# A change to a kernel

A Trainium2 kernel in Tile. Each change is traced through the code before it is run; then its result is given, and at the end why.

## The inputs

From the reference program:

~~~python
D_MODEL = 1024
BATCH = 1
SEQ = 256
DEPTH = 1
D_MIX = D_MODEL
D_A = D_MIX // 2
D_B = D_MIX - D_A
HEAD_CH = 64
N_HEADS_A = D_A // HEAD_CH
N_HEADS_B = D_B // HEAD_CH
CONV_A_WIDTH = 3
CONV_B_WIDTH = 31
D_IN = 3 * D_A + 2 * D_B
N_GROUPS = 4
EXPERTS_PER_GROUP = 8
N_EXPERTS = N_GROUPS * EXPERTS_PER_GROUP
TOP_K_IN_GROUP = 2
D_EXPERT = D_MODEL // 2
EPS = 1e-6
kernel_name = "hybrid_shortconv_conformer_hmoe_encoder"
_drawn_inputs = setup_inputs
def setup_inputs(seed: int = 0) -> dict:
    key = jax.random.key(seed)
    ks = jax.random.split(key, 20)
    f32 = jnp.float32
    nrm = lambda k, shape, scale: jax.random.normal(k, shape, f32) * scale
    L = DEPTH
    return {
        "x": jax.random.normal(ks[0], (BATCH, SEQ, D_MODEL), f32),
        "norm_mix_g": 1.0 + nrm(ks[1], (L, D_MODEL), 0.02),
        "w_in": nrm(ks[2], (L, D_MODEL, D_IN), D_MODEL ** -0.5),
        "conv_a_w": nrm(ks[3], (L, CONV_A_WIDTH, D_A), CONV_A_WIDTH ** -0.5),
        "conv_b_w": nrm(ks[4], (L, CONV_B_WIDTH, D_B), CONV_B_WIDTH ** -0.5),
        "conv_b_bias": nrm(ks[5], (L, D_B), 0.02),
        "ln_b_g": 1.0 + nrm(ks[6], (L, D_B), 0.02),
        "ln_b_b": nrm(ks[7], (L, D_B), 0.02),
        "beta_a": 1.0 + nrm(ks[8], (L, D_A), 0.02),
        "beta_b": 1.0 + nrm(ks[9], (L, D_B), 0.02),
        "w_out": nrm(ks[10], (L, D_MIX, D_MODEL), D_MIX ** -0.5),
        "norm_ffn_g": 1.0 + nrm(ks[11], (L, D_MODEL), 0.02),
        "w_route_group": nrm(ks[12], (L, D_MODEL, N_GROUPS), D_MODEL ** -0.5),
        "b_route_group": nrm(ks[13], (L, N_GROUPS), 0.01),
        "w_route_expert": nrm(ks[14], (L, D_MODEL, N_EXPERTS), D_MODEL ** -0.5),
        "b_route_expert": nrm(ks[15], (L, N_EXPERTS), 0.01),
        "w1": nrm(ks[16], (L, N_EXPERTS, D_MODEL, D_EXPERT), D_MODEL ** -0.5),
        "w3": nrm(ks[17], (L, N_EXPERTS, D_MODEL, D_EXPERT), D_MODEL ** -0.5),
        "w2": nrm(ks[18], (L, N_EXPERTS, D_EXPERT, D_MODEL), D_EXPERT ** -0.5),
        "norm_final_g": 1.0 + nrm(ks[19], (D_MODEL,), 0.02),
    }
def setup_inputs(seed=0):
    import zlib
    import numpy as np
    out = dict(_drawn_inputs(seed))
    spreads = {}
    factors = {'ln_b_g': 3.265,
     'ln_b_b': 3.61,
     'beta_a': 3.465,
     'beta_b': 3.23,
     'norm_ffn_g': 2.863,
     'b_route_group': 8.0,
     'b_route_expert': 4.232,
     'norm_final_g': 2.838}
    for name, (base, spread) in spreads.items():
        noise = np.random.default_rng([zlib.crc32(name.encode()), seed]).standard_normal(out[name].shape)
        drawn = base * np.exp(spread * noise) if base else spread * noise
        out[name] = __import__('jax').numpy.asarray(drawn.astype(out[name].dtype))
    for name, factor in factors.items():
        out[name] = (out[name] * factor).astype(out[name].dtype)
    return out
~~~

## The kernel

This version passes the check below.

~~~python
from contextlib import ExitStack
import concourse.bass as bass
import concourse.tile as tile
from concourse import mybir
from concourse.bass import ds
from concourse.masks import make_identity
from concourse._compat import with_exitstack
FT = mybir.dt.float32
FR = mybir.dt.float32r
BF = mybir.dt.bfloat16
I32 = mybir.dt.int32
U32 = mybir.dt.uint32
AF = mybir.ActivationFunctionType
OP = mybir.AluOpType
AX = mybir.AxisListType
PSUM = bass.MemoryType.PSUM
P = 128
T = 256
D = 1024
KD = D // P
CM = 512
NB = CM // P
E_ALL = 32
GRP = 4
EPG = E_ALL // GRP
F = 512
KF = F // P
CAP = 64
EPS = 1e-6
NEG = -1e30
BIG = 1024.0
RING = 22
WA, WB = 3, 31
HALO = (WB - 1) // 2
@with_exitstack
def encoder_kernel(ctx, tc, x, norm_mix_g, w_in, conv_a_w, conv_b_w, conv_b_bias, ln_b_g, ln_b_b,
                   beta_a, beta_b, w_out, norm_ffn_g, w_route_group, b_route_group,
                   w_route_expert, b_route_expert, w1, w3, w2, norm_final_g, out):
    nc = tc.nc
    PE, V, S, G = nc.tensor, nc.vector, nc.scalar, nc.gpsimd
    ring = ctx.enter_context(tc.tile_pool(name="ring", bufs=1))
    cst = ctx.enter_context(tc.tile_pool(name="cst", bufs=1))
    pacc = ctx.enter_context(tc.tile_pool(name="pacc", bufs=1, space=PSUM))
    ps = ctx.enter_context(tc.tile_pool(name="ps", bufs=2, space=PSUM))
    mixctx = ExitStack()
    mx = mixctx.enter_context(tc.tile_pool(name="mx", bufs=1))
    ctx.enter_context(tc.manual_schedule())
    stream = []
    w_in_v = w_in[0].rearrange("(p k) c -> p k c", k=KD)
    COL = {"i": 0, "b": 1, "c": 2, "v": 3, "g": 4}
    for h in range(2):
        for name in "gv":
            c0 = COL[name] * CM + 256 * h
            stream.append((("in", name, h), w_in_v[:, :, c0:c0 + 256]))
    for name in "cib":
        c0 = COL[name] * CM
        for h in range(2):
            stream.append((("in", name, h), w_in_v[:, 4 * h:4 * h + 4, c0:c0 + CM]))
    w_out_v = w_out[0].rearrange("(b p) d -> p b d", p=P)
    for j in range(4):
        stream.append((("out", j), w_out_v[:, 2 * j:2 * j + 2, :]))
    w1_v = w1[0].rearrange("e (p k) f -> e p k f", k=KD)
    w3_v = w3[0].rearrange("e (p k) f -> e p k f", k=KD)
    w2_v = w2[0].rearrange("e (p k) d -> e p k d", k=KF)
    NP = E_ALL // 2
    W = {"w1": (w1_v, 4), "w3": (w3_v, 4), "w2": (w2_v, 2)}
    seq = [(pr, nm) for pr in range(NP) for nm in ("w1", "w3", "w2") if pr < NP - 2 or nm != "w2"]
    for pr, nm in seq:
        wv, n = W[nm]
        for h in range(1 if (pr, nm) == (NP - 1, "w3") else 2):
            for e in (2 * pr, 2 * pr + 1):
                stream.append(((nm, e, h), wv[e][:, n * h:n * (h + 1), :]))
    for q in range(2):
        for e in (E_ALL - 2, E_ALL - 1):
            stream.append((("w3", e, 1 + q), w3_v[e][:, 4 + 2 * q:6 + 2 * q, :], ("w3", e), q * 1024))
    LAST2 = [(NP - 2, [(0, 256), (256, 256), (512, 256), (768, 256)]),
             (NP - 1, [(0, 256), (256, 256), (512, 256), (768, 128), (896, 128)])]
    COLS = LAST2[1][1]
    for i, c in [(0, 0), (1, 0), (0, 1), (1, 1), (0, 2), (0, 3), (1, 2), (1, 3), (1, 4)]:
        pr, (c0, n) = LAST2[i][0], LAST2[i][1][c]
        for e in (2 * pr, 2 * pr + 1):
            stream.append((("w2", e, c), w2_v[e][:, :, c0:c0 + n], ("w2", e, c0 // 512), c0 % 512 * KF))
    tiles, owner = {}, {}
    free = [(0, n) for n in range(RING)]
    order, shared = [1000], {}
    nxt, keep = [0], [0]
    def slot(key, dt=FT, name="wt"):
        free.sort()
        owner[key] = free.pop(0)[1]
        return ring.tile([P, 2048], dt, name=name, tag=f"w{owner[key]}")
    def done(*keys, rank=None):
        for key in keys:
            order[0] += 1
            free.append((rank or order[0], owner.pop(key)))
    def both(*keys):
        return [(w, key) for key in keys for w in ("hi", "lo")]
    def fill(upto=None, spare=None):
        spare = keep[0] if spare is None else spare
        while nxt[0] < (len(stream) if upto is None else upto):
            key, src, *part = stream[nxt[0]]
            own = part[0] if part else key
            if own not in shared:
                if len(free) <= spare:
                    break
                shared[own] = slot(own)
            o = part[1] if part else 0
            tv = shared[own][:, o:o + src.shape[1] * src.shape[2]].rearrange("p (a b) -> p a b", a=src.shape[1])
            nc.sync.dma_start(out=tv, in_=src)
            tiles[key] = tv
            nxt[0] += 1
    NPR = WB + WA + 5
    R_B, R_A, R_BIAS, R_LG, R_LB, R_BA, R_BB = 0, WB, WB + WA, WB + WA + 1, WB + WA + 2, WB + WA + 3, WB + WA + 4
    vb = mx.tile([P, NB, T], FT, name="vb")
    prow = vb.rearrange("p a b -> p (a b)")[0:NPR, 0:CM]
    s1 = slot("s1")
    ub = s1[:, 0:NB * (T + 2 * HALO)].rearrange("p (b t) -> p b t", b=NB)
    n = NB * (T + 2 * HALO)
    uab = [s1[:, n + i * (T + 2):n + (i + 1) * (T + 2)] for i in range(2)]
    rb = s1[:, 2048 - T:]
    s2 = slot("s2").rearrange("p (n t) -> p n t", t=T)
    g1 = cst.tile([P, KD], FT, name="g1")
    S.dma_start(out=g1, in_=norm_mix_g.rearrange("o (p k) -> (o p) k", k=KD))
    S.dma_start(out=prow[0:WB], in_=conv_b_w[0])
    S.dma_start(out=prow[R_A:R_A + WA], in_=conv_a_w[0])
    S.dma_start(out=prow[R_BA:R_BA + 1], in_=beta_a)
    S.dma_start(out=prow[R_BB:R_BB + 1], in_=beta_b)
    x1 = cst.tile([P, 2, D], FT, name="x1")
    xv = x[0].rearrange("(h p) d -> p h d", p=P)
    nc.sync.dma_start(out=x1[:, 0], in_=xv[:, 0])
    nc.sync.dma_start(out=x1[:, 1], in_=xv[:, 1])
    fill(2)
    for r, a in ((R_BIAS, conv_b_bias), (R_LG, ln_b_g), (R_LB, ln_b_b)):
        nc.sync.dma_start(out=prow[r:r + 1], in_=a)
    fill(4)
    epst = cst.tile([P, 1], FT, name="epst")
    V.memset(epst, EPS)
    warm = cst.tile([P, 1], FT, name="warm")
    S.activation(warm, epst, AF.Sqrt)
    ident = cst.tile([P, P], FT, name="ident")
    make_identity(nc, ident)
    NR = 8 + E_ALL
    g2 = cst.tile([P, KD], FT, name="g2")
    g2r = mx.tile([KD, P], FT, name="g2r")
    wr = cst.tile([P, KD, NR], FT, name="wr")
    brow = cst.tile([1, NR], FT, name="brow")
    V.memset(wr[:, :, GRP:8], 0.0)
    V.memset(brow[:, GRP:8], NEG)
    fill(10)
    nc.sync.dma_start(out=g2, in_=norm_ffn_g.rearrange("o (p k) -> (o p) k", k=KD))
    gf8 = cst.tile([KD, P], FT, name="gf8")
    nc.sync.dma_start(out=gf8, in_=norm_final_g.rearrange("(k p) -> k p", k=KD))
    nc.sync.dma_start(out=g2r, in_=norm_ffn_g.rearrange("o (k p) -> (o k) p", k=KD))
    nc.sync.dma_start(out=wr[:, :, 0:GRP], in_=w_route_group[0].rearrange("(k p) r -> p k r", k=KD))
    nc.sync.dma_start(out=wr[:, :, 8:NR], in_=w_route_expert[0].rearrange("(k p) r -> p k r", k=KD))
    nc.sync.dma_start(out=brow[:, 0:GRP], in_=b_route_group)
    nc.sync.dma_start(out=brow[:, 8:NR], in_=b_route_expert)
    fill(12)
    onesd = cst.tile([P, P], FT, name="onesd")
    V.memset(onesd, 1.0 / CM)
    hsel = cst.tile([P, 2], FT, name="hsel")
    V.memset(hsel, 0.0)
    for a in range(2):
        V.memset(hsel[64 * a:64 * a + 64, a:a + 1], 1.0 / 64.0)
    onerow = cst.tile([1, P], FT, name="onerow")
    V.memset(onerow, 1.0)
    ones_bf = cst.tile([P, P], BF, name="ones_bf")
    V.memset(ones_bf, 1.0)
    tri = cst.tile([P, P], BF, name="tri")
    G.memset(tri, 1.0)
    G.affine_select(out=tri, in_=tri, compare_op=OP.is_gt, fill=0.0, base=0,
                    pattern=[[1, P]], channel_multiplier=-1)
    iota = cst.tile([P, CAP], FT, name="iota")
    G.iota(iota, pattern=[[1, CAP]], base=0, channel_multiplier=0, allow_small_or_imprecise_dtypes=True)
    ioe = cst.tile([P, E_ALL], FT, name="ioe")
    G.iota(ioe, pattern=[[1, E_ALL]], base=0, channel_multiplier=0, allow_small_or_imprecise_dtypes=True)
    gid = cst.tile([P, GRP, EPG], FT, name="gid")
    G.iota(gid, pattern=[[1, GRP], [0, EPG]], base=0, channel_multiplier=0,
           allow_small_or_imprecise_dtypes=True)
    def acc_tiles():
        return [[pacc.tile([P, 512], FT, name=f"acc{a}{b}", tag=f"acc{a}{b}") for b in range(2)]
                for a in range(2)]
    ntmp = [0]
    def tmp():
        ntmp[0] += 1
        return s2[:, ntmp[0] % 8]
    hT = mx.tile([P, KD, T], FT, name="hT")
    ca, y, xT = hT[:, 0:NB], hT[:, NB:], hT
    ss = cst.tile([P, 2], FT, name="ss")
    r1 = cst.tile([P, 2], FT, name="r1")
    pt = [t for row in acc_tiles() for t in row]
    prb = ps.tile([P, T], FT, name="prb", tag="mm")
    for _ in range(14):
        PE.transpose(prb[:, 0:P], ident, ident)
    for h in range(2):
        jk = s1[:, 0:D]
        V.scalar_tensor_tensor(jk, x1[:, h], 1.0, x1[:, h], op0=OP.mult, op1=OP.mult, accum_out=ss[:, h:h + 1])
        xk = x1[:, h].rearrange("p (d k) -> p k d", k=KD)
        for k in range(KD):
            PE.transpose(pt[k // 2][:, (k % 2) * T + h * P:(k % 2) * T + h * P + P], xk[:, k], ident)
    S.activation(r1, ss, AF.Sqrt, bias=epst, scale=1.0 / D)
    V.reciprocal(r1, r1)
    for h in range(2):
        PE.transpose(prb[:, h * P:(h + 1) * P], r1[:, h:h + 1].to_broadcast([P, P]), ident)
    S.copy(rb, prb)
    for k in range(KD):
        V.scalar_tensor_tensor(hT[:, k], pt[k // 2][:, (k % 2) * T:(k % 2) * T + T], g1[:, k:k + 1], rb,
                               op0=OP.mult, op1=OP.mult)
    G.memset(ub[:, :, 0:HALO], 0.0)
    G.memset(ub[:, :, T + HALO:], 0.0)
    for ua in uab:
        G.memset(ua[:, 0:1], 0.0)
        G.memset(ua[:, T + 1:], 0.0)
    xhi = slot("xhi", FR, "xhi").rearrange("p (k t) -> p k t", k=KD)
    xlo = slot("xlo", FR, "xlo").rearrange("p (k t) -> p k t", k=KD)
    hi, lo = {}, {}
    gvh = slot("gvh", FR, "gvh").rearrange("p (n k c) -> p n k c", n=2, k=KD)
    gvl = slot("gvl", FR, "gvl").rearrange("p (n k c) -> p n k c", n=2, k=KD)
    def split_first(n, what):
        w = tiles["in", "gv"[n], 0][:, :, P:2 * P]
        if what == "hi":
            S.copy(gvh[:, n], w)
            hi["gv"[n]] = gvh[:, n]
        else:
            V.tensor_tensor(gvl[:, n], w, gvh[:, n].bitcast(FT), op=OP.subtract)
            lo["gv"[n]] = gvl[:, n]
    def split_hi(key):
        w = tiles[key]
        h_ = slot(("hi", key), FR, "whi").rearrange("p (a b) -> p a b", a=w.shape[1])
        S.copy(h_, w)
        hi[key] = h_
    def split_lo(key, rank, eng=G):
        w = tiles.pop(key)
        l_ = slot(("lo", key), FR, "wlo").rearrange("p (a b) -> p a b", a=w.shape[1])
        eng.tensor_tensor(l_, w, hi[key].bitcast(FT), op=OP.subtract)
        lo[key] = l_
        done(key, rank=rank)
    NPJ = [0]
    def proj(name, b, between=None):
        NPJ[0] += 1
        p = ps.tile([P, T], FT, name="pj", tag=("h", "mm")[NPJ[0] % 2])
        if name in "gv" and b < 2:
            n = [name] * KD
            sl = [(k, slice(0, P)) for k in range(KD)]
        elif name in "gv":
            n = [("in", name, b // 2)] * KD
            sl = [(k, slice(b % 2 * P, (b % 2 + 1) * P)) for k in range(KD)]
        else:
            n = [("in", name, k // 4) for k in range(KD)]
            sl = [(k % 4, slice(b * P, (b + 1) * P)) for k in range(KD)]
        if b == 0 and name in "gv":
            w = tiles["in", name, 0]
            for k in range(KD):
                PE.matmul(p, w[:, k, 0:P], hT[:, k], start=(k == 0), stop=(k == KD - 1))
            return p
        for k in range(KD):
            w = hi[n[k]][:, sl[k][0], sl[k][1]]
            PE.matmul(p, w, xhi[:, k], start=(k == 0), stop=False)
            PE.matmul(p, w, xlo[:, k], start=False, stop=False)
        if between:
            between()
        for k in range(KD):
            PE.matmul(p, lo[n[k]][:, sl[k][0], sl[k][1]], xhi[:, k], start=False, stop=(k == KD - 1))
        return p
    cacc = [pacc.tile([P, 512], FT, name=f"ca{b}", tag=f"acc0{b}") for b in range(2)]
    ready = [False] * NB
    prm = cst.tile([P, NB, NPR], FT, name="prm")
    def conv_one(b):
        a = cacc[b % 2][:, (b // 2) * T:(b // 2) * T + T]
        w = lambda j: prm[:, b, R_B + j:R_B + j + 1]
        V.tensor_scalar(a, ub[:, b, 0:T], w(0), prm[:, b, R_BIAS:R_BIAS + 1], op0=OP.mult, op1=OP.add)
        yield
        for j in range(1, WB):
            V.scalar_tensor_tensor(vb[:, b] if j == WB - 1 else a, ub[:, b, j:j + T], w(j), a,
                                   op0=OP.mult, op1=OP.add)
            yield
    def conv_b():
        run, nxt = [], 0
        while run or nxt < NB:
            while len(run) < 2 and nxt < NB and ready[nxt]:
                run.append(conv_one(nxt))
                nxt += 1
            if not run:
                yield False
                continue
            g = run.pop(0)
            if next(g, "end") != "end":
                run.append(g)
                yield True
    taps = conv_b()
    def run_taps(n):
        for _ in range(n):
            if next(taps, False) is False:
                return
    def sig(p):
        sg = tmp()
        S.activation(sg, p, AF.Sigmoid)
        return sg
    def val(b, sg):
        p = proj("v", b)
        V.tensor_tensor(ub[:, b, HALO:HALO + T], p, sg, op=OP.mult)
        ready[b] = True
    G_, V_, C_, I_, B_ = [[("in", n, h) for h in range(2)] for n in "gvcib"]
    pgt = proj("g", 0)
    split_first(0, "hi")
    for k in (0, 4):
        S.copy(xhi[:, k:k + 4], hT[:, k:k + 4])
        V.tensor_tensor(xlo[:, k:k + 4], hT[:, k:k + 4], xhi[:, k:k + 4].bitcast(FT), op=OP.subtract)
    split_first(0, "lo")
    split_first(1, "hi")
    split_first(1, "lo")
    sg = sig(pgt)
    pp = ps.tile([P, NB, NPR], FT, name="pp", tag="mm")
    for b in range(NB):
        PE.transpose(pp[:, b, :], prow[:, b * P:(b + 1) * P], ident[:NPR, :NPR])
    V.tensor_copy(prm, pp)
    val(0, sg)
    split_hi(G_[1])
    split_lo(G_[1], 23)
    run_taps(13)
    pgt = proj("g", 1)
    split_hi(V_[1])
    sg = sig(pgt)
    split_lo(V_[1], 28)
    val(1, sg)
    done(G_[0], V_[0], rank=17)
    done("gvh", "gvl", rank=22)
    fill(14)
    split_hi(C_[0])
    split_lo(C_[0], 32)
    run_taps(13)
    sg = sig(proj("g", 2))
    val(2, sg)
    split_hi(C_[1])
    split_lo(C_[1], 37)
    split_hi(I_[0])
    run_taps(13)
    sg = sig(proj("g", 3))
    val(3, sg)
    S.activation(warm, epst, AF.Sqrt)
    done(*both(G_[1], V_[1]), rank=35)
    split_lo(I_[0], 41)
    split_hi(I_[1])
    split_lo(I_[1], 46)
    split_hi(B_[0])
    split_lo(B_[0], 50)
    fill(spare=3)
    uas = {}
    def a_in(b):
        ai = tmp()
        S.copy(ai, proj("i", b))
        ua = uab[b % 2]
        G.tensor_tensor(ua[:, 1:T + 1], ai, ca[:, b], op=OP.mult)
        uas[b] = ua
    def a_conv(b):
        ua = uas.pop(b)
        for j in range(WA):
            t = y[:, b] if j == 0 else tmp()
            S.mul(t, ua[:, j:j + T], prm[:, b, R_A + j:R_A + j + 1])
            if j:
                G.tensor_tensor(y[:, b], y[:, b], t, op=OP.add)
    def a_out(b, between=None):
        V.tensor_tensor(y[:, b], proj("b", b, between), y[:, b], op=OP.mult)
    hst, sqh = {}, {}
    def head_stat(g0, b, first):
        if first:
            if b == 0:
                hst[g0] = ps.tile([P, NB, 2, 2], FT, name="hs", tag="mm")
            sqh[b] = tmp()
            S.activation(sqh[b], y[:, g0 + b], AF.Square)
            return
        for n in (b, b + 1):
            for h in range(2):
                PE.matmul(hst[g0][:, n, h], sqh[n][:, h * P:(h + 1) * P], hsel, start=True, stop=True)
    def head_factor(g0, b0, n, copy):
        rs = mx.tile([P, NB, 2, 2], FT, name="rs", bufs=2)
        S.activation(rs[:, 0:n], hst[g0][:, b0:b0 + n], AF.Sqrt, bias=epst)
        V.reciprocal(rs[:, 0:n], rs[:, 0:n])
        out_ = []
        for b in range(n):
            rx = tmp().rearrange("p (h a c) -> p h a c", h=2, a=2)
            copy[b](rx, rs[:, b, :, :, None].to_broadcast([P, 2, 2, 64]))
            out_.append(rx)
        return out_
    def head_bcast(*rxs):
        p = ps.tile([P, 2, T], FT, name="hb", tag="h")
        for i, rx in enumerate(rxs):
            for h in range(2):
                PE.transpose(p[:, i, h * P:(h + 1) * P], rx[:, h].rearrange("p a b -> p (a b)"), ident)
        return [p[:, i] for i in range(len(rxs))]
    for b in (0, 2):
        pc = []
        pc.append(proj("c", b, lambda: pc.append(None)))
        S.copy(ca[:, b], pc[-1])
        S.copy(ca[:, b + 1], proj("c", b + 1))
        if b == 0:
            split_hi(B_[1])
            split_lo(B_[1], 55)
    done(*both(*C_), rank=45)
    fill(spare=2)
    a_in(0)
    split_hi(("out", 2))
    a_in(1)
    split_hi(("out", 3))
    a_conv(0)
    a_in(2)
    a_conv(1)
    a_in(3)
    a_conv(2)
    done(*both(*I_), rank=56)
    fill(spare=2)
    run_taps(94 - 39)
    ascale = {}
    def a_head(b, n):
        for i, r in enumerate(head_factor(0, b, n, [S.copy] * n)):
            ascale[b + i] = r
    def a_scale(b0):
        for b, p in zip((b0, b0 + 1), head_bcast(ascale[b0], ascale[b0 + 1])):
            t = tmp()
            S.mul(t, p, prm[:, b, R_BA:R_BA + 1])
            G.tensor_tensor(y[:, b], y[:, b], t, op=OP.mult)
    acc1 = [pacc.tile([P, 512], FT, name=f"acc1{b}", tag=f"acc1{b}") for b in range(2)]
    accs = [None, acc1]
    def oproj_a(blk, h, nh):
        w = tiles["out", blk // 2][:, blk % 2, nh * 512:(nh + 1) * 512]
        PE.matmul(accs[h][nh], y[:, blk, h * P:(h + 1) * P], w, start=(blk == 0), stop=False)
    a_out(0)
    run_taps(5)
    a_out(1)
    head_stat(0, 0, True)
    a_conv(3)
    run_taps(7)
    head_stat(0, 1, True)
    a_out(2, lambda: head_stat(0, 0, False))
    a_head(0, 2)
    run_taps(8)
    a_out(3, lambda: a_scale(0))
    split_lo(("out", 2), 71)
    done(*both(*B_), "xhi", "xlo", rank=66)
    yhl = slot("yhl", FR, "yhl").rearrange("p (a b t) -> p a b t", a=2, b=NB)
    yhi, ylo = yhl[:, 0], yhl[:, 1]
    head_stat(0, 2, True)
    oproj_a(0, 1, 0)
    oproj_a(0, 1, 1)
    head_stat(0, 3, True)
    run_taps(6)
    head_stat(0, 2, False)
    a_head(2, 2)
    oproj_a(1, 1, 0)
    oproj_a(1, 1, 1)
    a_scale(2)
    split_lo(("out", 3), 78)
    run_taps(200)
    done("s1")
    mu = ps.tile([P, T], FT, name="mu", tag="mm")
    for b in range(NB):
        PE.matmul(mu, onesd, vb[:, b], start=(b == 0), stop=(b == NB - 1))
    fill()
    accs[0] = [pacc.tile([P, 512], FT, name=f"acc0{b}", tag=f"acc0{b}") for b in range(2)]
    rest = [(2, 1, 0), (2, 1, 1), (3, 1, 0), (3, 1, 1)] + [(blk, 0, nh) for blk in range(NB) for nh in range(2)]
    def more(n):
        for _ in range(n):
            if rest:
                oproj_a(*rest.pop(0))
    sqs = ca
    more(1)
    for b in range(NB):
        V.tensor_tensor(vb[:, b], vb[:, b], mu, op=OP.subtract)
        S.activation(sqs[:, b], vb[:, b], AF.Square)
    for b in range(1, NB):
        V.tensor_tensor(sqs[:, 0], sqs[:, 0], sqs[:, b], op=OP.add)
    more(2)
    va = ps.tile([P, 2], FT, name="va", tag="mm")
    for h in range(2):
        PE.matmul(va[:, h:h + 1], sqs[:, 0, h * P:(h + 1) * P], onesd[:, 0:1], start=True, stop=True)
    more(1)
    rv = mx.tile([P, 2], FT, name="rv")
    S.activation(rv, va, AF.Sqrt, bias=epst)
    S.activation(warm, epst, AF.Silu)
    V.reciprocal(rv, rv)
    prv = ps.tile([P, T], FT, name="prv", tag="mm")
    for h in range(2):
        PE.transpose(prv[:, h * P:(h + 1) * P], rv[:, h:h + 1].to_broadcast([P, P]), ident)
    more(2)
    hst[NB] = ps.tile([P, NB, 2, 2], FT, name="hs", tag="mm")
    for b in range(NB):
        V.tensor_tensor(vb[:, b], vb[:, b], prv, op=OP.mult)
        S.activation(vb[:, b], vb[:, b], AF.Silu, bias=prm[:, b, R_LB:R_LB + 1],
                     scale=prm[:, b, R_LG:R_LG + 1])
    S.activation(warm, epst, AF.Sqrt)
    for b in range(NB):
        sq = tmp()
        V.tensor_tensor(sq, vb[:, b], vb[:, b], op=OP.mult)
        for h in range(2):
            PE.matmul(hst[NB][:, b, h], sq[:, h * P:(h + 1) * P], hsel, start=True, stop=True)
    more(1)
    rsb = head_factor(NB, 0, NB, [V.tensor_copy, S.copy, V.tensor_copy, S.copy])
    more(1)
    for b in range(NB):
        if b % 2 == 0:
            hbs = head_bcast(rsb[b], rsb[b + 1])
        p = hbs[b % 2]
        V.scalar_tensor_tensor(vb[:, b], vb[:, b], prm[:, b, R_BB:R_BB + 1], p, op0=OP.mult, op1=OP.mult)
        S.copy(yhi[:, b], vb[:, b])
        V.tensor_tensor(ylo[:, b], vb[:, b], yhi[:, b].bitcast(FT), op=OP.subtract)
    more(8)
    done(("out", 0), ("out", 1), "s2")
    fill()
    def oproj(blk, h, c0, n):
        o = accs[h][c0 // 512][:, c0 % 512:c0 % 512 + n]
        ts_ = slice(h * P, (h + 1) * P)
        cs = slice(c0, c0 + n)
        wh = hi["out", 2 + blk // 2][:, blk % 2, cs]
        wl = lo["out", 2 + blk // 2][:, blk % 2, cs]
        PE.matmul(o, yhi[:, blk, ts_], wh, start=False, stop=False)
        PE.matmul(o, yhi[:, blk, ts_], wl, start=False, stop=False)
        PE.matmul(o, ylo[:, blk, ts_], wh, start=False, stop=(blk == NB - 1 and (c0 + n) % 512 == 0))
    lg = cst.tile([P, 2, NR], FT, name="lg")
    gm = cst.tile([P, 2, 8], FT, name="gm")
    gi = cst.tile([P, 2, 8], U32, name="gi")
    gf = cst.tile([P, 2], FT, name="gf")
    le = cst.tile([P, 2, E_ALL], FT, name="le")
    gidf = gid.rearrange("p a b -> p (a b)")
    em = cst.tile([P, 2, 8], FT, name="em")
    ei = cst.tile([P, 2, 8], U32, name="ei")
    ef = cst.tile([P, 2, 2], FT, name="ef")
    m1 = cst.tile([P, 2, E_ALL], FT, name="m1")
    m2 = cst.tile([P, 2, E_ALL], FT, name="m2")
    mb = cst.tile([P, 2, E_ALL], BF, name="mb")
    pm = cst.tile([P, 2, E_ALL], FT, name="pm")
    def route_a(h):
        V.max(gm[:, h], lg[:, h, 0:8])
        V.max_index(gi[:, h], gm[:, h], lg[:, h, 0:8])
        V.tensor_copy(gf[:, h:h + 1], gi[:, h, 0:1])
        V.tensor_scalar(le[:, h], gidf, gf[:, h:h + 1], NEG, op0=OP.not_equal, op1=OP.mult)
        V.tensor_tensor(le[:, h], le[:, h], lg[:, h, 8:NR], op=OP.add)
        V.max(em[:, h], le[:, h])
        V.max_index(ei[:, h], em[:, h], le[:, h])
    def route_b(h):
        V.tensor_copy(ef[:, h], ei[:, h, 0:2])
        V.tensor_scalar(m1[:, h], ioe, ef[:, h, 0:1], None, op0=OP.is_equal)
        V.scalar_tensor_tensor(mb[:, h], ioe, ef[:, h, 1:2], m1[:, h], op0=OP.is_equal, op1=OP.add)
        V.tensor_scalar(pm[:, h], mb[:, h], -BIG, BIG, op0=OP.mult, op1=OP.add)
    pg = ps.tile([P, KD], FT, name="pg", tag="mm")
    PE.transpose(pg, g2r, ident[:KD, :KD])
    V.tensor_tensor(wr, wr, pg[:, :, None].to_broadcast([P, KD, NR]), op=OP.mult)
    bb = cst.tile([P, NR], FT, name="bb")
    pbb = ps.tile([P, NR], FT, name="pbb", tag="mm")
    PE.matmul(pbb, onerow, brow, start=True, stop=True)
    S.copy(bb, pbb)
    r2 = cst.tile([P, 2], FT, name="r2")
    s4 = cst.tile([P, 2, 4], FT, name="s4")
    def residual(h, q, dve=False):
        sl = slice(q * 256, (q + 1) * 256)
        V.tensor_tensor(x1[:, h, sl], accs[h][q // 2][:, q % 2 * 256:q % 2 * 256 + 256], x1[:, h, sl], op=OP.add)
        if not dve:
            S.activation(vb[:, q], x1[:, h, sl], AF.Square, accum_out=s4[:, h, q:q + 1])
    def square(h, q):
        sl = slice(q * 256, (q + 1) * 256)
        V.scalar_tensor_tensor(vb[:, q], x1[:, h, sl], 1.0, x1[:, h, sl], op0=OP.mult, op1=OP.mult,
                               accum_out=s4[:, h, q:q + 1])
    def turn_x(h, q, copy):
        p = ps.tile([P, 2, P], FT, name="xtp", tag="h")
        for k in range(2):
            PE.transpose(p[:, k], x1[:, h, (2 * q + k) * P:(2 * q + k + 1) * P], ident)
        copy(xT[:, 2 * q:2 * q + 2, h * P:(h + 1) * P], p)
    def logits(h, q):
        hs = slice(h * P, (h + 1) * P)
        if q == 0:
            pls[h] = ps.tile([P, NR], FT, name="pl", tag="mm")
        for k in range(2 * q, 2 * q + 2):
            PE.matmul(pls[h], xT[:, k, hs], wr[:, k], start=(k == 0), stop=(k == KD - 1))
    def scale2(h):
        V.tensor_reduce(out=ss[:, h:h + 1], in_=s4[:, h], axis=AX.X, op=OP.add)
        S.activation(r2[:, h:h + 1], ss[:, h:h + 1], AF.Sqrt, bias=epst, scale=1.0 / D)
        V.reciprocal(r2[:, h:h + 1], r2[:, h:h + 1])
    def finish(h):
        V.scalar_tensor_tensor(lg[:, h], pls[h], r2[:, h:h + 1], bb, op0=OP.mult, op1=OP.add)
    pls = {}
    def onehot_half(g, pr, h, sc):
        for e in range(2):
            n = 2 * pr + e
            V.tensor_scalar(g[:, h, e * CAP:(e + 1) * CAP], iota, pm[:, h, n:n + 1], sc(h, n),
                            op0=OP.is_equal, op1=OP.mult)
    def oproj_b(h, c0, n, between=None):
        for blk in range(NB):
            oproj(blk, h, c0, n)
            if between and blk == 1:
                between()
    def add_b(h, c0, n):
        for q in range(c0 // 256, (c0 + n) // 256):
            residual(h, q)
    pos = ps.tile([P, 2, E_ALL], FT, name="pos", tag="mm")
    def slot_of(h):
        if h:
            PE.matmul(pos[:, 1], ones_bf, mb[:, 0], start=True, stop=False)
            PE.matmul(pos[:, 1], tri, mb[:, 1], start=False, stop=True)
        else:
            PE.matmul(pos[:, 0], tri, mb[:, 0], start=True, stop=True)
        V.tensor_tensor(pm[:, h], pos[:, h], pm[:, h], op=OP.add)
    oproj_b(0, 0, 512)
    add_b(0, 0, 512)
    oproj_b(0, 512, 512)
    add_b(0, 512, 512)
    turn_x(0, 0, S.copy)
    turn_x(0, 1, V.tensor_copy)
    scale2(0)
    oproj_b(1, 0, 512)
    add_b(1, 0, 512)
    turn_x(0, 2, S.copy)
    turn_x(0, 3, S.copy)
    logits(0, 0)
    logits(0, 1)
    def mid():
        logits(0, 2)
        logits(0, 3)
        finish(0)
        route_a(0)
        turn_x(1, 0, S.copy)
        turn_x(1, 1, S.copy)
    oproj_b(1, 512, 512, mid)
    residual(1, 2, True)
    residual(1, 3, True)
    turn_x(1, 2, S.copy)
    square(1, 2)
    turn_x(1, 3, V.tensor_copy)
    S.activation(vb[:, 3], x1[:, 1, 768:], AF.Square, accum_out=s4[:, 1, 3:4])
    scale2(1)
    for q in range(4):
        logits(1, q)
    route_b(0)
    finish(1)
    route_a(1)
    slot_of(0)
    done(*both(("out", 2), ("out", 3)), "yhl")
    gt0 = slot("gt0")[:, 0:4 * CAP].rearrange("p (h s) -> p h s", h=2)
    fill()
    dummy = ps.tile([P, P], FT, name="dummy", tag="h")
    for _ in range(16):
        PE.transpose(dummy, ident, ident)
    route_b(1)
    onehot_half(gt0, 0, 0, lambda h, n: r2[:, h:h + 1])
    slot_of(1)
    onehot_half(gt0, 0, 1, lambda h, n: r2[:, h:h + 1])
    mixctx.close()
    wk = ctx.enter_context(tc.tile_pool(name="wk", bufs=1))
    def onehot(pr, sc):
        g = wk.tile([P, 2, 2 * CAP], FT, name="gt", bufs=2)
        for h in range(2):
            onehot_half(g, pr, h, sc)
        return g
    def gather_half(xg, g, q):
        p = ps.tile([P, 4, P], FT, name="gp", tag="mm")
        for k in range(4):
            for h in range(2):
                xk = x1[:, h].rearrange("p (d k) -> p k d", k=KD)
                PE.matmul(p[:, k], xk[:, 4 * q + k], g[:, h], start=(h == 0), stop=(h == 1))
        V.tensor_tensor(xg[:, 4 * q:4 * q + 4], p,
                        g2[:, 4 * q:4 * q + 4, None].to_broadcast([P, 4, P]), op=OP.mult)
    def xg_tile():
        return wk.tile([P, KD, 2 * CAP], FT, name="xg")
    xgs = {0: xg_tile()}
    for q in range(2):
        gather_half(xgs[0], gt0, q)
    done("gt0")
    w12 = cst.tile([P, 2, 2], FT, name="w12")
    pe_ = cst.tile([P, 2, GRP], FT, name="pe_")
    psel = cst.tile([P, 2], FT, name="psel")
    ngm = cst.tile([P, 2], FT, name="ngm")
    nem = cst.tile([P, 2], FT, name="nem")
    V.tensor_scalar(ngm, gm[:, :, 0], -1.0, None, op0=OP.mult)
    V.tensor_scalar(nem, em[:, :, 0], -1.0, None, op0=OP.mult)
    for h in range(2):
        S.activation(pe_[:, h], lg[:, h, 0:GRP], AF.Exp, bias=ngm[:, h:h + 1], accum_out=psel[:, h:h + 1])
        S.activation(w12[:, h], em[:, h, 0:2], AF.Exp, bias=nem[:, h:h + 1])
    wsum = cst.tile([P, 2], FT, name="wsum")
    V.tensor_tensor(wsum, w12[:, :, 0], w12[:, :, 1], op=OP.add)
    V.tensor_tensor(wsum, wsum, psel, op=OP.mult)
    V.reciprocal(wsum, wsum)
    cw = cst.tile([P, 2, E_ALL], FT, name="cw")
    V.tensor_tensor(w12, w12, wsum[:, :, None].to_broadcast([P, 2, 2]), op=OP.mult)
    V.tensor_tensor(m2, mb, m1, op=OP.subtract)
    V.tensor_tensor(m2, m2, w12[:, :, 1:2].to_broadcast([P, 2, E_ALL]), op=OP.mult)
    V.tensor_tensor(m1, m1, w12[:, :, 0:1].to_broadcast([P, 2, E_ALL]), op=OP.mult)
    V.tensor_tensor(cw, m1, m2, op=OP.add)
    cnt = ps.tile([P, E_ALL], FT, name="cnt", tag="mm")
    PE.matmul(cnt, ones_bf, mb[:, 0], start=True, stop=False)
    PE.matmul(cnt, ones_bf, mb[:, 1], start=False, stop=True)
    cmax = cst.tile([P, 1], FT, name="cmax")
    V.tensor_reduce(out=cmax, in_=cnt, axis=AX.X, op=OP.max)
    cint = cst.tile([P, 1], I32, name="cint")
    V.tensor_copy(cint, cmax)
    accm = acc_tiles()
    def spread(g, gw=None):
        p = ps.tile([P, 2, P], FT, name="gwp", tag="mm")
        for h in range(2):
            PE.transpose(p[:, h], g[:, h], ident)
        gw = wk.tile([P, 2, P], FT, name="gw") if gw is None else gw
        S.copy(gw, p)
        return gw
    acts = {}
    def hidden(pr, nms=("w1", "w3"), meanwhile={}):
        xg = xgs[pr]
        sl = None
        for nm in nms:
            p = ps.tile([P, F], FT, name="ph", tag="h")
            for k in range(KD):
                for e in range(2):
                    if pr == NP - 1 and nm == "w3" and k >= 4:
                        w = tiles[nm, 2 * pr + e, k // 2 - 1][:, k % 2]
                    else:
                        w = tiles[nm, 2 * pr + e, k // 4][:, k % 4]
                    PE.matmul(p[e * CAP:(e + 1) * CAP], xg[:, k, e * CAP:(e + 1) * CAP], w,
                              start=(k == 0), stop=(k == KD - 1))
                if k % 4 == 3 and (nm, 2 * pr, k // 4) in owner:
                    done(*[(nm, 2 * pr + e, k // 4) for e in range(2)])
                    fill()
                if k % 4 == 3 and (nm, k // 4) in meanwhile:
                    meanwhile[nm, k // 4]()
            if nm == "w1":
                acts[pr] = wk.tile([P, F], FT, name="sl", bufs=1)
                S.activation(acts[pr], p, AF.Silu)
        if "w3" in nms:
            V.tensor_tensor(acts[pr], p, acts[pr], op=OP.mult)
        return acts[pr]
    def turn(a, at=None):
        p = ps.tile([P, KF, P], FT, name="tp", tag="mm")
        ak = a.rearrange("p (f k) -> p k f", k=KF)
        for k in range(KF):
            PE.transpose(p[:, k], ak[:, k], ident)
        at = wk.tile([P, KF, P], FT, name="at") if at is None else at
        V.tensor_copy(at, p)
        return at
    def down(pr, at):
        pn = [ps.tile([P, 512], FT, name="yp", tag="mm") for _ in range(2)]
        for kh in range(2):
            for nh in range(2):
                for k in (2 * kh, 2 * kh + 1):
                    for e in range(2):
                        w = tiles["w2", 2 * pr + e, kh]
                        PE.matmul(pn[nh][e * CAP:(e + 1) * CAP], at[:, k, e * CAP:(e + 1) * CAP],
                                  w[:, k % 2, nh * 512:(nh + 1) * 512], start=(k == 0), stop=(k == KF - 1))
            done(*[("w2", 2 * pr + e, kh) for e in range(2)])
            fill()
        ys = []
        for nh in range(2):
            ysb = wk.tile([P, 512], FT, name="ysb", bufs=2)
            S.copy(ysb, pn[nh])
            ys.append(ysb)
        return ys
    def combine(pr, gw, ys):
        for h in range(2):
            for nh in range(2):
                PE.matmul(accm[h][nh], gw[:, h], ys[nh], start=(pr == 0), stop=(pr == NP - 3))
    def general():
        top = nc.values_load(cint[0:1, 0:1], min_val=0, max_val=T)
        with tc.If(top > CAP):
            gen = slot("gen")
            cr, cr2 = [gen[:, i * 2 * E_ALL:(i + 1) * 2 * E_ALL].rearrange("p (h e) -> p h e", h=2) for i in range(2)]
            dg2 = gen[:, 1024:1024 + 2 * P].rearrange("p (h t) -> p h t", h=2)
            V.tensor_scalar(cr, pm, float(CAP), None, op0=OP.is_ge)
            V.tensor_tensor(cr, cr, cw, op=OP.mult)
            tT = slot("tT").rearrange("p (k t) -> p k t", k=KD)
            for h in range(2):
                V.tensor_scalar(dg2[:, h], ident, r2[:, h:h + 1], None, op0=OP.mult)
                xk = x1[:, h].rearrange("p (d k) -> p k d", k=KD)
                for k in range(KD):
                    p = ps.tile([P, P], FT, name="ftp", tag="mm")
                    PE.matmul(p, xk[:, k], dg2[:, h], start=True, stop=True)
                    V.tensor_scalar(tT[:, k, h * P:(h + 1) * P], p, g2[:, k:k + 1], None, op0=OP.mult)
            with tc.For_i(0, E_ALL) as e:
                def fetch(wv, k, n):
                    ts = []
                    for h in range(2):
                        tv = slot((k, n, len(owner))).rearrange("p (a b) -> p a b", b=n)
                        nc.sync.dma_start(out=tv, in_=wv[ds(e, 1)][0][:, h * (k // 2):(h + 1) * (k // 2), :])
                        ts.append(tv)
                    return ts
                f1 = fetch(w1_v, KD, F)
                f3 = fetch(w3_v, KD, F)
                f2 = fetch(w2_v, KF, D)
                for h in range(2):
                    hs = []
                    for f in (f1, f3):
                        p = ps.tile([P, F], FT, name="fh", tag="h")
                        for k in range(KD):
                            PE.matmul(p, tT[:, k, h * P:(h + 1) * P], f[k // 4][:, k % 4],
                                      start=(k == 0), stop=(k == KD - 1))
                        hs.append(p)
                    sl = gen[:, 256:256 + F]
                    S.activation(sl, hs[0], AF.Silu)
                    a = sl
                    V.scalar_tensor_tensor(a, hs[1], cr[:, h, 0:1], sl, op0=OP.mult, op1=OP.mult)
                    at = turn(a, gen[:, 1536:].rearrange("p (k t) -> p k t", k=KF))
                    for nh in range(2):
                        p = ps.tile([P, 512], FT, name="fy", tag="mm")
                        for k in range(KF):
                            PE.matmul(p, at[:, k], f2[k // 2][:, k % 2, nh * 512:(nh + 1) * 512],
                                      start=(k == 0), stop=(k == KF - 1))
                        sl_ = slice(nh * 512, (nh + 1) * 512)
                        V.tensor_tensor(x1[:, h, sl_], p, x1[:, h, sl_], op=OP.add)
                V.tensor_copy(cr2[:, :, 0:E_ALL - 1], cr[:, :, 1:E_ALL])
                V.tensor_copy(cr[:, :, 0:E_ALL - 1], cr2[:, :, 0:E_ALL - 1])
    prev = None
    for pr in range(NP - 1):
        gn = onehot(pr + 1, lambda h, n: r2[:, h:h + 1])
        gs = onehot(pr, lambda h, n: cw[:, h, n:n + 1])
        keep[0] = 2 * int(pr == NP - 3)
        if pr < NP - 2:
            a = hidden(pr, meanwhile={("w1", 1): lambda: combine(*prev)} if prev else {})
            xgs[pr + 1] = xg_tile()
            if prev is None:
                gather_half(xgs[1], gn, 0)
            gw = spread(gs)
            at = turn(a)
            for q in range(0 if prev is not None else 1, 2):
                gather_half(xgs[pr + 1], gn, q)
            prev = (pr, gw, down(pr, at))
        else:
            combine(*prev)
            xl = slot("xl")
            xg = xgs[pr + 1] = slot("xgl")[:, 0:KD * 2 * CAP].rearrange("p (k s) -> p k s", k=KD)
            gfb = xl[:, D:]
            def gains_bcast(nh):
                p = ps.tile([P, 512], FT, name="gfp", tag="mm")
                for k in range(4):
                    PE.matmul(p[:, k * P:(k + 1) * P], ident[0:KD, 4 * nh + k:4 * nh + k + 1].to_broadcast([KD, P]),
                              gf8, start=True, stop=True)
                S.copy(gfb[:, nh * 512:(nh + 1) * 512], p)
            def mid():
                gather_half(xg, gn, 1)
                gsl.append(onehot(pr + 1, lambda h, n: cw[:, h, n:n + 1]))
            gsl = []
            a = hidden(pr, meanwhile={("w1", 1): lambda: gather_half(xg, gn, 0), ("w3", 0): mid})
            gw = spread(gs)
            gwl = spread(gsl[0], xl[:, 0:2 * P].rearrange("p (h t) -> p h t", h=2))
            gains_bcast(0)
            gains_bcast(1)
    ats = []
    hidden(NP - 1, ("w1",), {("w1", 0): lambda: ats.append(turn(a))})
    general()
    S.activation(warm, epst, AF.Sqrt)
    for h in range(2):
        for nh in range(2):
            sl = slice(nh * 512, (nh + 1) * 512)
            V.tensor_tensor(x1[:, h, sl], accm[h][nh], x1[:, h, sl], op=OP.add)
    a = hidden(NP - 1, ("w3",))
    atl = turn(a, xl[:, 2 * P:2 * P + KF * P].rearrange("p (k t) -> p k t", k=KF))
    s6 = cst.tile([P, 2, len(COLS)], FT, name="s6")
    xo = slot("xo").rearrange("p (h d) -> p h d", h=2)
    ysl = slot("ysl").rearrange("p (i n) -> p i n", n=256)
    def down_col(i, c, at):
        pr, cols = LAST2[i]
        n = cols[c][1]
        p = ps.tile([P, n], FT, name="yp", tag="mm")
        for k in range(KF):
            for e in range(2):
                PE.matmul(p[e * CAP:(e + 1) * CAP], at[:, k, e * CAP:(e + 1) * CAP],
                          tiles["w2", 2 * pr + e, c][:, k], start=(k == 0), stop=(k == KF - 1))
        ysb = ysl[:, 2 * (c % 4) + i, 0:n]
        S.copy(ysb, p)
        return ysb
    pls = {}
    def combine_a(c, ysb):
        for h in range(2):
            pool, tag = (pacc, f"acc{h}{c % 2}") if c < 4 else (ps, "h")
            pls[c, h] = pool.tile([P, COLS[c][1]], FT, name="last", tag=tag)
            PE.matmul(pls[c, h], gw[:, h], ysb, start=True, stop=False)
    def combine_b(c, ysb):
        c0, n = COLS[c]
        sl = slice(c0, c0 + n)
        for h in range(2):
            PE.matmul(pls[c, h], gwl[:, h], ysb, start=False, stop=True)
            V.tensor_tensor(x1[:, h, sl], pls[c, h], x1[:, h, sl], op=OP.add)
            if h and c == len(COLS) - 1:
                V.scalar_tensor_tensor(gwl[:, h], x1[:, h, sl], 1.0, x1[:, h, sl], op0=OP.mult, op1=OP.mult,
                                       accum_out=s6[:, h, c:c + 1])
            else:
                S.activation(xo[:, 0, sl], x1[:, h, sl], AF.Square, accum_out=s6[:, h, c:c + 1])
    def gains(c):
        c0, n = COLS[c]
        V.tensor_tensor(xo[:, 1, c0:c0 + n], x1[:, 1, c0:c0 + n], gfb[:, c0:c0 + n], op=OP.mult)
    yb, ya = {}, {}
    for c in range(2):
        ya[c] = down_col(0, c, ats[0])
        if c:
            combine_b(c - 1, yb[c - 1])
        yb[c] = down_col(1, c, atl)
        combine_a(c, ya[c])
    ya[2] = down_col(0, 2, ats[0])
    combine_b(1, yb[1])
    gains(0)
    ya[3] = down_col(0, 3, ats[0])
    combine_a(2, ya[2])
    combine_a(3, ya[3][:, 0:128])
    combine_a(4, ya[3][:, 128:256])
    gains(1)
    yb[2] = down_col(1, 2, atl)
    yb[3] = down_col(1, 3, atl)
    combine_b(2, yb[2])
    yb[4] = down_col(1, 4, atl)
    combine_b(3, yb[3])
    combine_b(4, yb[4])
    gains(2)
    V.tensor_reduce(out=ss, in_=s6, axis=AX.X, op=OP.add)
    S.activation(r2, ss, AF.Sqrt, bias=epst, scale=1.0 / D)
    gains(len(COLS) - 2)
    gains(len(COLS) - 1)
    V.reciprocal(r2, r2)
    ov = out[0].rearrange("(h p) d -> p h d", p=P)
    for c0, n in ((0, 256), (256, 256), (512, 512)):
        sl = slice(c0, c0 + n)
        V.scalar_tensor_tensor(x1[:, 0, sl], x1[:, 0, sl], r2[:, 0:1], gfb[:, sl], op0=OP.mult, op1=OP.mult)
        nc.sync.dma_start(out=ov[:, 0, sl], in_=x1[:, 0, sl])
        S.mul(x1[:, 1, sl], xo[:, 1, sl], r2[:, 1:2])
        nc.sync.dma_start(out=ov[:, 1, sl], in_=x1[:, 1, sl])
_INS = ["x", "norm_mix_g", "w_in", "conv_a_w", "conv_b_w", "conv_b_bias", "ln_b_g", "ln_b_b",
        "beta_a", "beta_b", "w_out", "norm_ffn_g", "w_route_group", "b_route_group",
        "w_route_expert", "b_route_expert", "w1", "w3", "w2", "norm_final_g"]
_OUTS = [((1, 256, 1024), "float32")]
def kernel(**inputs):
    import numpy as _np
    import concourse.bacc as _bacc
    import concourse.tile as _tile
    from concourse.bass_utils import run_bass_kernel_spmd as _run
    nc = _bacc.Bacc("TRN2", target_bir_lowering=False, num_devices=1)
    arrays, args = {}, []
    for name in _INS:
        a = _np.ascontiguousarray(inputs[name])
        arrays[f"in_{name}_dram"] = a
        args.append(nc.dram_tensor(f"in_{name}_dram", a.shape, mybir.dt.from_np(a.dtype), kind="ExternalInput").ap())
    for i, (shape, dtype) in enumerate(_OUTS):
        dt = mybir.dt.from_np(_np.dtype(dtype))
        args.append(nc.dram_tensor(f"out_{i}_dram", shape, dt, kind="ExternalOutput").ap())
    with _tile.TileContext(nc) as tc:
        encoder_kernel(tc, *args)
    r = _run(nc, [arrays], core_ids=[0])
    got = tuple(r.results[0][f"out_{i}_dram"] for i in range(len(_OUTS)))
    return got[0]
~~~

## The check

Each version is built for the chip and then run in the instruction-level simulator with its race detector on. The run must end, and the outputs must be finite and agree with the reference within bounds. A version can fail by a data race, a semaphore race, a deadlock, NaN or inf, wrong values, a read of memory that it has not written, or a refusal by the build. The simulator fills memory that was never written with NaN and refuses most reads of bytes that still belong to an earlier tile. Tile gives a tile its slot at its first write; tiles of one tag take their slots in the order in which the code first writes them, while other ready work may be reordered; a deadlock over slots is found when the kernel is built. The race detector takes semaphore waits and drains, with what follows from them, as order. Queue order serves between TensorE's matmuls and transposes, except in the row-tile case below; on another engine it does not order a compute instruction's write after an earlier compute instruction's read, whatever the distance. It also counts as data races, when nothing orders them, two engines on one PSUM bank and 32-partition quadrant, reads included; two matmuls from different row tiles of one tiling mode into one bank and quadrant; and two Pool instructions in which different Q7 cores both read or both write the same 16 partitions, the cores being counted from each operand's start partition. A wait on an engine's compute instruction covers its earlier compute instructions. Most reads of SBUF or PSUM bytes last written under another tensor's name are refused, padding included.

## Change 1, to the kernel above

~~~diff
--- before.py
+++ after.py
@@ -67,19 +67,23 @@
     seq = [(pr, nm) for pr in range(NP) for nm in ("w1", "w3", "w2") if pr < NP - 2 or nm != "w2"]
     for pr, nm in seq:
         wv, n = W[nm]
-        for h in range(1 if (pr, nm) == (NP - 1, "w3") else 2):
+        for h in range(2 if (pr, nm) != (NP - 1, "w3") else 0):
             for e in (2 * pr, 2 * pr + 1):
                 stream.append(((nm, e, h), wv[e][:, n * h:n * (h + 1), :]))
-    for q in range(2):
-        for e in (E_ALL - 2, E_ALL - 1):
-            stream.append((("w3", e, 1 + q), w3_v[e][:, 4 + 2 * q:6 + 2 * q, :], ("w3", e), q * 1024))
     LAST2 = [(NP - 2, [(0, 256), (256, 256), (512, 256), (768, 256)]),
              (NP - 1, [(0, 256), (256, 256), (512, 256), (768, 128), (896, 128)])]
     COLS = LAST2[1][1]
-    for i, c in [(0, 0), (1, 0), (0, 1), (1, 1), (0, 2), (0, 3), (1, 2), (1, 3), (1, 4)]:
-        pr, (c0, n) = LAST2[i][0], LAST2[i][1][c]
-        for e in (2 * pr, 2 * pr + 1):
-            stream.append((("w2", e, c), w2_v[e][:, :, c0:c0 + n], ("w2", e, c0 // 512), c0 % 512 * KF))
+    W3 = [(0, 4), (4, 2), (6, 2)]
+    for i, c in [(2, 0), (0, 0), (2, 1), (2, 2), (0, 1), (1, 0), (0, 2), (0, 3), (1, 1), (1, 2), (1, 3), (1, 4)]:
+        for e in range(2):
+            if i == 2:
+                k0, n = W3[c]
+                e += E_ALL - 2
+                stream.append((("w3", e, c), w3_v[e][:, k0:k0 + n, :], ("w3", e, k0 // 4), k0 % 4 * F))
+            else:
+                pr, (c0, n) = LAST2[i][0], LAST2[i][1][c]
+                e += 2 * pr
+                stream.append((("w2", e, c), w2_v[e][:, :, c0:c0 + n], ("w2", e, c0 // 512), c0 % 512 * KF))
     tiles, owner = {}, {}
     free = [(0, n) for n in range(RING)]
     order, shared = [1000], {}
@@ -752,6 +756,7 @@
             for nh in range(2):
                 PE.matmul(accm[h][nh], gw[:, h], ys[nh], start=(pr == 0), stop=(pr == NP - 3))
     def general():
+        before = set(owner)
         top = nc.values_load(cint[0:1, 0:1], min_val=0, max_val=T)
         with tc.If(top > CAP):
             gen = slot("gen")
@@ -800,6 +805,7 @@
                         V.tensor_tensor(x1[:, h, sl_], p, x1[:, h, sl_], op=OP.add)
                 V.tensor_copy(cr2[:, :, 0:E_ALL - 1], cr[:, :, 1:E_ALL])
                 V.tensor_copy(cr[:, :, 0:E_ALL - 1], cr2[:, :, 0:E_ALL - 1])
+        done(*[key for key in owner if key not in before])
     prev = None
     for pr in range(NP - 1):
         gn = onehot(pr + 1, lambda h, n: r2[:, h:h + 1])
@@ -843,8 +849,6 @@
         for nh in range(2):
             sl = slice(nh * 512, (nh + 1) * 512)
             V.tensor_tensor(x1[:, h, sl], accm[h][nh], x1[:, h, sl], op=OP.add)
-    a = hidden(NP - 1, ("w3",))
-    atl = turn(a, xl[:, 2 * P:2 * P + KF * P].rearrange("p (k t) -> p k t", k=KF))
     s6 = cst.tile([P, 2, len(COLS)], FT, name="s6")
     xo = slot("xo").rearrange("p (h d) -> p h d", h=2)
     ysl = slot("ysl").rearrange("p (i n) -> p i n", n=256)
@@ -880,24 +884,28 @@
         c0, n = COLS[c]
         V.tensor_tensor(xo[:, 1, c0:c0 + n], x1[:, 1, c0:c0 + n], gfb[:, c0:c0 + n], op=OP.mult)
     yb, ya = {}, {}
-    for c in range(2):
-        ya[c] = down_col(0, c, ats[0])
-        if c:
-            combine_b(c - 1, yb[c - 1])
-        yb[c] = down_col(1, c, atl)
-        combine_a(c, ya[c])
+    def after_first():
+        ya[0] = down_col(0, 0, ats[0])
+    a = hidden(NP - 1, ("w3",), {("w3", 0): after_first})
+    combine_a(0, ya[0])
+    atl = turn(a, xl[:, 2 * P:2 * P + KF * P].rearrange("p (k t) -> p k t", k=KF))
+    ya[1] = down_col(0, 1, ats[0])
+    yb[0] = down_col(1, 0, atl)
+    combine_a(1, ya[1])
     ya[2] = down_col(0, 2, ats[0])
+    combine_b(0, yb[0])
+    ya[3] = down_col(0, 3, ats[0])
+    combine_a(2, ya[2])
+    yb[1] = down_col(1, 1, atl)
+    combine_a(3, ya[3][:, 0:128])
+    combine_a(4, ya[3][:, 128:256])
+    yb[2] = down_col(1, 2, atl)
     combine_b(1, yb[1])
     gains(0)
-    ya[3] = down_col(0, 3, ats[0])
-    combine_a(2, ya[2])
-    combine_a(3, ya[3][:, 0:128])
-    combine_a(4, ya[3][:, 128:256])
+    yb[3] = down_col(1, 3, atl)
+    yb[4] = down_col(1, 4, atl)
+    combine_b(2, yb[2])
     gains(1)
-    yb[2] = down_col(1, 2, atl)
-    yb[3] = down_col(1, 3, atl)
-    combine_b(2, yb[2])
-    yb[4] = down_col(1, 4, atl)
     combine_b(3, yb[3])
     combine_b(4, yb[4])
     gains(2)
~~~

### Trace

1. The diff, in order.
 - Stream: pair 15's `w3` leaves the `seq` loop (`range(... else 0)`). A merged tail list interleaves it with the column pieces of `w2`. Ring keys become `("w3", e, k0 // 4)`.
 - `general()`: takes `before = set(owner)`, and after the `If` calls `done` on each new key, so ring slots are freed.
 - The calls `a = hidden(NP - 1, ("w3",))` and `turn` move below the `xo` and `ysl` slots.
 - Tail: `down_col(0, 0)` runs from inside `hidden` through `meanwhile`. The calls to `down_col`, `combine_a`, `combine_b` and `gains` are reordered. This touches PSUM tags `acc{h}{c%2}` (pool `pacc`, `bufs=1`), `mm` and `h` (pool `ps`, `bufs=2`), and the buffers `ysl`, `xl` and `xo`.

2. Stream keys. `W3 = [(0, 4), (4, 2), (6, 2)]`.
 - c=0: key `("w3", e, 0)`, own `("w3", e, 0)`, offset 0, size 4·512 = 2048.
 - c=1: own `("w3", e, 1)`, offset 0, size 1024.
 - c=2: same own, offset 2·512 = 1024, size 1024. It fills the slot exactly.
 - `hidden` reads `tiles[nm, e, k // 4][:, k % 4]` for k=0..3, and `tiles[nm, e, k // 2 - 1][:, k % 2]` for k=4..7. That gives pieces 1, 1, 2, 2 with rows 0, 1, 0, 1, which match.
 - For `w2`, pair 15, c=4: c0=896, own half 1, offset 384·4 = 1536, size 128·4 = 512, ending at 2048.
 All of these fit.

3. Ring slots. Does the tail still find 22 slots enough?
 - In pair 13 `keep[0]` is 2, so 20 slots hold stream tiles when pair 14 starts, and `xl` and `xgl` take the other two.
 - Those 20 are pair 14 `w1` 4 and `w3` 4, pair 15 `w1` 4, and tail 8: `w3` c0 2, `w2` 28/29 half 0 2, `w3` half 1 2, `w2` 30/31 half 0 2.
 - `hidden(14)` frees 2 at `w1` k=3, which `w2` 28/29 half 1 takes, and 2 at k=7, which `w2` 30/31 half 1 takes. The stream is then exhausted.
 - Pair 14's `w3` frees 4 and pair 15's `w1` frees 4, so 8 are free.
 - `general` takes `gen`, `tT` and six fetches, which is 8.
 So `slot("xo")`, now ahead of the `w3` frees, would find nothing. The new `done(*[key for key in owner if key not in before])` returns the 8 slots. `xo` gets the slot of `gen` and `ysl` that of `tT`. No pop from an empty list occurs.

4. Is reuse after the `If` ordered? `gen` and `tT` are accessed only inside the `If`, and `xo` and `ysl` are first written after it. No access to `gen` or `tT` follows. PSUM tiles `fh` and `fy` made inside the `If` already give their tags to later `ph` and `yp` tiles by the same mechanism. No read of `xo` or `ysl` precedes its write: `xo[:, 1]` is written by `gains` before `S.mul`, and `ysl` pieces by `S.copy` before the matmuls that read them.

5. The `meanwhile` call. At `w3` k=3, `done(("w3", 30, 0), ("w3", 31, 0))` runs, `fill()` finds the stream empty, then `after_first` runs `down_col(0, 0, ats[0])`. Its `yp` is on `mm`, while the open `ph` is on `h`, hence another bank, and the start flag of one does not clear the other. The Trainium skill's PSUM page confines what a first matmul clears to its own bank and quadrants. `ats[0]` was written in the `w1` pass, and `ysl` exists before the call. At k=7 `("w3", 30, 1)` is in `owner` and is freed. Nothing asks for a slot afterwards.

6. `ysl` indices are `2 * (c % 4) + i`. `yb[4]` lands at index 1, where `yb[0]` was. `combine_b(0, yb[0])` stands before `yb[4] = down_col(1, 4, atl)`, so the overwrite follows its reader through the tile's dependency. The other pieces have indices of their own.

7. The `acc` tags under the new order. `combine_a` makes `pls[c, h]` with `(pacc, f"acc{h}{c % 2}") if c < 4`, in a pool with `bufs=1`; its last users are the matmul and the add in `combine_b(c)`. By hand:
 - `combine_a(0, ya[0])`: takes `acc00` and `acc10`. The `accm` tiles there were read by the `V.tensor_tensor` adds earlier.
 - `combine_a(1, ya[1])`: takes `acc01` and `acc11`.
 - `combine_b(0, yb[0])`: ends the c=0 tiles.
 - `combine_a(2, ya[2])`: needs `acc00` and `acc10`, which are free after that.
 - `yb[1] = down_col(1, 1, atl)`.
 - `combine_a(3, ya[3][:, 0:128])`: 3 % 2 = 1, so it needs `acc01` and `acc11`.
 - `combine_a(4, ...)`, then `yb[2] = down_col(1, 2, atl)`.
 - `combine_b(1, yb[1])`: only here are the c=1 tiles last used.
 Is c=1 finished when c=3 asks for its slot? It is not: `combine_b(1)` stands three calls later.

8. Could that wait be met? The first write of `pls[3, 0]` is a matmul with `start=True`, which needs the only slot of `acc01`. That slot is released only after `PE.matmul(pls[1, 0], gwl[:, 0], ysb, start=False, stop=True)` and the vector add in `combine_b(1)`. Both matmuls are on TensorE, and the blocked one is earlier in the code. The kernel enters `tc.manual_schedule()`, whose name indicates that the written order is kept. TensorE then stands at `combine_a(3)`, and the matmul that would free the slot is behind it. The old order had `combine_b(1, yb[1])` before `combine_a(3, ...)`, so this wait is new.

9. The one escape is reordering. `combine_b(1)` depends on `yb[1]`, `gwl` and `pls[1]`, all earlier than `combine_a(3)`, so a scheduler free to move it forward could break the cycle. The printed lines do not show how the manual mode treats ready work, but its name speaks against such a move.

10. Remaining places. `combine_a(4)` takes two `h` tiles after `ph` was read by the multiply in `hidden`. `gains(0)` through `gains(4)` each follow their `combine_b`. `s6` columns 0..4 are all written before the reduce. `atl` lies in `xl[:, 256:768]`, apart from `gwl` at 0:256 and `gfb` from 1024. No further fault appears.

11. Weighing. Ring arithmetic, stream keys and `ysl` reuse close. The fault is in step 7: with one buffer per `acc` tag, `combine_a(3)` asks for the slot of `pls[1, h]` before `combine_b(1)` has used it for the last time. The forecast is a cycle over a PSUM slot, found when the kernel is built; only a reordering of TensorE work against the manual order would avoid it.

Verdict before the run: it deadlocks (chance of passing: 5 in 100).

### Result

The version deadlocked.

~~~text
DeadlockException: Deadlock detected!
Tile last_3585 (needed by I-3586, InstMatmult from kernel.py::871) is waiting for a slot of tag 'acc01' of pool 'pacc' (bufs=1); all of that tag's slots are held by last_3541.
If the tiles on a line above must be live at the same time, raise bufs= for their tag or give some of them another tag.
  line 942, in kernel: with _tile.TileContext(nc) as tc:
~~~

## Trying a fix

Steps 7 and 8 found this: `last_3585` is `pls[3, 0]`, first written by I-3586 in `combine_a(3, ...)`, and `last_3541` is `pls[1, 0]`, holding `acc01` with `bufs=1`. The repair puts `combine_b(1, yb[1])` ahead; delaying `combine_a(3)` and `combine_a(4)` keeps `yb[2]` between.

~~~diff
--- before.py
+++ after.py
@@ -898,8 +898,8 @@
     combine_a(2, ya[2])
     yb[1] = down_col(1, 1, atl)
+    yb[2] = down_col(1, 2, atl)
+    combine_b(1, yb[1])
     combine_a(3, ya[3][:, 0:128])
     combine_a(4, ya[3][:, 128:256])
-    yb[2] = down_col(1, 2, atl)
-    combine_b(1, yb[1])
     gains(0)
     yb[3] = down_col(1, 3, atl)
~~~

`combine_b(1)` now ends the use of `acc01` and `acc11` before `combine_a(3)` asks for them; `combine_a(2)` already follows `combine_b(0)`. `ya[3]` stays at `ysl` index 6, which neither `yb[2]` at 5 nor a later piece touches. The two `h` tiles of `combine_a(4)` fit two buffers. The deadlock may have hidden a fault in the ring slots reused after `general` or in the nested `down_col`, but the counts there close, so a pass is likely. Chance of passing: 88 in 100.

The patched version passed the check.

The run confirms that the new order closes the slot cycle and that the deadlock hid no second fault that the check finds; the patched version was not run on a chip. The patch cures the fault and keeps the new stream, `general` and the nested `down_col`. It gives up the early place of `combine_a(3)`, and also that of `combine_a(4)`, which the fault did not require: c=4 takes tag `h` of `ps`, not an `acc` tag.

## Why change 1 failed

The rule that decides the case: with one buffer per tag, where an engine keeps its written order, a tile's last use on that engine has to be written before that engine's first write of the next tile of that tag. It comes from `bufs=1` on `pacc`, the tag `f"acc{h}{c % 2}"` and the statement in the check that tiles of one tag are first written in code order. That statement leaves other ready work free to move; the build shows that `combine_b(1)` was not moved ahead of `combine_a(3)`, although it needs nothing that `combine_a(3)` makes. Before the change, `combine_b(1, yb[1])` stood ahead of `combine_a(3, ya[3][:, 0:128])`, which protected these lines.

On a chip. The build stops while the instructions are being ordered, so no program exists and nothing reaches a chip.

The trace in hindsight. Step 7 decided it, with the right tag, holder and order; step 8 added why the release cannot come first. Recounted, these hold: in step 3 `general` takes 2 + 6 = 8 slots, which its `done` returns, and in step 6 `yb[4]` and `yb[0]` both have index 1, with `combine_b(0)` ahead. Steps 8 and 9 rested on a guess about `tc.manual_schedule()`, whose behaviour is not printed; the result shows that no reordering rescued this build. The patched version, which keeps the stream, `general` and `hidden` edits, also settles for the simulator the ring and `ysl` questions of steps 3 to 6; for step 4 that holds for the side of the `If` that the run took, which is not printed.

To carry over. When calls that take tiles from a `bufs=1` tag are reordered, list per tag the taker and the last user in the new order, and check that each tile's last use is written before the next taker's first write, unless the scheduler is known to move that use forward.
